# A change to a kernel

A Trainium2 kernel in raw Bass for eight cores. Each change is traced through the code before it is run; then its result is given, and at the end why.

## The inputs

From the reference program:

~~~python
D_MODEL = 1024
BATCH = 32
SEQ = 2048
DEPTH = 4
DEC_BATCH = 8
DEC_SEQ = 32
PAST_LEN = 2048
CHUNK = 64
N_MIXERS = 2
EXPAND = 2
E_A = EXPAND * D_MODEL
E_B = EXPAND * D_MODEL
CONV_W = 3
POOL_WINDOWS = (2, 4, 8, 16)
N_POOL_GROUPS = len(POOL_WINDOWS)
G_B = E_B // N_POOL_GROUPS
POOL_HIST = max(POOL_WINDOWS) - 1
P_DIM = 256
N_A = (DEPTH + 1) // 2
N_B = DEPTH // 2
EPS = 1e-6
kernel_name = "hybrid_conv_pool_stream_step"
def setup_inputs(seed: int = 0) -> dict:
    key = jax.random.key(seed)
    ks = jax.random.split(key, 20)
    f32 = jnp.float32
    nrm = lambda k, s, sc: jax.random.normal(k, s, f32) * sc
    return {
        "x_prompt": nrm(ks[0], (BATCH, SEQ, D_MODEL), 1.0),
        "x_sample": nrm(ks[1], (DEC_BATCH, DEC_SEQ, D_MODEL), 1.0),
        "state_conv": nrm(ks[2], (N_A, DEC_BATCH, CONV_W - 1, E_A), 1.0),
        "state_pool": nrm(ks[3], (N_B, DEC_BATCH, POOL_HIST, E_B), 1.0),
        "p_prompt": nrm(ks[4], (DEPTH, BATCH, SEQ, P_DIM), 1.0),
        "p_sample": nrm(ks[5], (DEPTH, DEC_BATCH, DEC_SEQ, P_DIM), 1.0),
        "norm_g": 1.0 + nrm(ks[6], (DEPTH, D_MODEL), 0.05),
        "w_in_a": nrm(ks[7], (N_A, D_MODEL, 4 * E_A), D_MODEL ** -0.5),
        "conv_w_a": nrm(ks[8], (N_A, CONV_W, E_A), CONV_W ** -0.5),
        "w_out_a": nrm(ks[9], (N_A, E_A, D_MODEL), 0.5 * E_A ** -0.5),
        "w_in_b": nrm(ks[10], (N_B, D_MODEL, 2 * E_B), D_MODEL ** -0.5),
        "w_grp_b": nrm(ks[11], (N_B, N_POOL_GROUPS, G_B, G_B), G_B ** -0.5),
        "scale_b": 1.0 + nrm(ks[12], (N_B, E_B), 0.1),
        "w_out_b": nrm(ks[13], (N_B, E_B, D_MODEL), 0.5 * E_B ** -0.5),
        "w_pe": nrm(ks[14], (DEPTH, P_DIM, D_MODEL), P_DIM ** -0.5),
        "w_pg": nrm(ks[15], (DEPTH, D_MODEL, D_MODEL), D_MODEL ** -0.5),
        "final_g": 1.0 + nrm(ks[16], (D_MODEL,), 0.05),
    }
~~~

## The kernel

This version passes the check below. Parts that the changes do not touch are left out, as marked.

~~~python
import numpy as np
import concourse.bass as bass
import concourse.mybir as mybir
from concourse.bass_utils import run_bass_kernel_spmd
F32 = mybir.dt.float32
BF16 = mybir.dt.bfloat16
AF = mybir.ActivationFunctionType
ALU = mybir.AluOpType
NCORE = 8
D = 1024
NC_D = 8
E = 2048
NC_E = 16
DEPTH = 4
SEQ = 2048
TP = 1024
TS = 32
# ... lines 18 to 24 stand in the diff
NROW = 8
STAGGER = True
WARM_A = 10
WARM_B = 18
C_G = 0
C_FG = 32
C_CW = 40
# ... lines 32 to 56 stand in the diff
        self.h = h
        self.n = 0
class Buf:
    __slots__ = ("w", "r")
    def __init__(self):
        self.w = None
        self.r = []
class Gen:
    ENG = ("pe", "act", "dve", "pool", "sp")
    def __init__(self, sem_handles):
        self.free_sems = list(sem_handles)
# ... lines 68 to 71 left out
    def new_sem(self):
        return Sem(self.free_sems.pop(0))
    def new_dma_sem(self):
        s = self.new_sem()
        self.dma_sems.append(s)
        return s
    def _wait(self, e, ev):
# ... lines 79 to 88 left out
        self.ops[e].append(("wait", s, v))
# ... lines 90 to 106 left out
    def emit(self, e, fn, reads=(), writes=(), inc=True):
        self._deps(e, reads, writes)
        s = self.prog[e]
        if inc:
            s.n += 1
            ev = (s, s.n)
            self.ops[e].append(("ins", fn, s, 1))
        else:
            ev = (s, s.n + 1)
            self.ops[e].append(("ins", fn, None, 0))
        self._mark(ev, reads, writes)
    def dma(self, q, out_ap, in_ap, sem, reads=(), writes=()):
        self._deps(q, reads, writes)
        if sem.n > 0:
            self._wait(q, (sem, sem.n))
        sem.n += 16
        ev = (sem, sem.n)
        self.ops[q].append(("ins", (lambda eng: eng.dma_start(out=out_ap, in_=in_ap)), sem, 16))
        self._mark(ev, reads, writes)
# ... lines 126 to 129 left out
    def replay(self, e, eng):
# ... lines 131 to 137 left out
    def mm(self, out, lhsT, rhs, start, stop, reads, writes, flag):
        self.emit("pe", (lambda t: t.matmul(out, lhsT, rhs, start=start, stop=stop)),
                  reads, writes, inc=flag)
    def act(self, out, in_, func, reads, writes, scale=None, bias=None):
        kw = {}
        if scale is not None:
            kw["scale"] = scale
        if bias is not None:
            kw["bias"] = bias
        self.emit("act", (lambda a: a.activation(out=out, in_=in_, func=func, **kw)), reads, writes)
    def tt(self, out, in0, in1, op, reads, writes):
        self.emit("dve", (lambda v: v.tensor_tensor(out=out, in0=in0, in1=in1, op=op)), reads, writes)
    def stt(self, out, in0, scalar, in1, op0, op1, reads, writes):
        self.emit("dve", (lambda v: v.scalar_tensor_tensor(out=out, in0=in0, scalar=scalar, in1=in1,
# ... lines 152 to 157 stand in the diff
    def __init__(self, T, x_src, p_src, y_dst, first, last, is_prompt, st_out):
        self.T = T
        self.x_src = x_src
        self.p_src = p_src
        self.y_dst = y_dst
        self.first = first
        self.last = last
        self.is_prompt = is_prompt
        self.st_out = st_out
        self.segs = [(s, min(512, T - s)) for s in range(0, T, 512)]
def build_program():
# ... lines 169 to 171 left out
    xs = dt("xs", [128, NC_D, TS], F32, kind="ExternalInput").ap()
    pp = dt("pp", [NTILE_P, DEPTH, 128, 2, TP], F32, kind="ExternalInput").ap()
    psm = dt("psm", [DEPTH, 128, 2, TS], F32, kind="ExternalInput").ap()
    sci = dt("sci", [128, 2, NC_E, 2], F32, kind="ExternalInput").ap()
    spi = dt("spi", [128, 2, NC_E, 15], F32, kind="ExternalInput").ap()
    cstd = dt("cst", [128, NCONST], F32, kind="ExternalInput").ap()
    wst = dt("wst", [128, WTOT], F32, kind="ExternalInput").ap()
# ... lines 179 to 188 stand in the diff
        BUF = [sb("bufA", [128, NC_E, TP], BF16), sb("bufB", [128, NC_E, TP], BF16)]
        Hf = [b_.bitcast(F32) for b_ in BUF]
        xb = sb("xb", [128, NC_D, TP], BF16)
        pb = sb("pb", [128, 2, 2, TP], BF16)
# ... lines 193 to 202 stand in the diff
        junk = sb("junk", [128, 512], BF16)
        SW = 64
        BUF_s = [sb("bufAs", [128, NC_E, SW], BF16), sb("bufBs", [128, NC_E, SW], BF16)]
        Hf_s = [b_.bitcast(F32) for b_ in BUF_s]
        xb_s = sb("xbs", [128, NC_D, SW], BF16)
# ... lines 208 to 217 stand in the diff
        xb_b = [[Buf(), Buf()] for _ in range(NC_D)]
        pb_b = [Buf(), Buf()]
# ... lines 220 to 229 stand in the diff
        junk_b = Buf()
        bank_b = [Buf() for _ in range(8)]
        s_w = [g.new_dma_sem() for _ in range(NSLOT)]
        s_x = [g.new_dma_sem() for _ in range(NC_D)]
        s_p = [g.new_dma_sem(), g.new_dma_sem()]
# ... lines 235 to 250 stand in the diff
        cxs.P = [[Buf() for _ in range(NC_D)] for _ in range(2)]
        cxs.xb, cxs.xb_b = xb_s, [[Buf(), Buf()] for _ in range(NC_D)]
# ... lines 253 to 262 stand in the diff
        def next_bank():
            b = state["bank"]
            while b in state["hold"]:
# ... lines 266 to 293 stand in the diff
            return tile.cx.Hf[tile.hb][:, 2 * c + si, 0:n]
        def hfull(tile, c):
            if tile.T == TP:
                return tile.cx.Hf[tile.hb][:, 2 * c:2 * c + 2, :]
            return tile.cx.Hf[tile.hb][:, 2 * c, 0:tile.T]
        def yv(tile, j, cs, n):
            return tile.cx.BUF[1 - tile.hb][:, j, cs:cs + n]
        def hB(tile, c):
            return tile.cx.P[tile.hb][c]
        def yB(tile, j):
            return tile.cx.P[1 - tile.hb][j // 2]
        def rr(tile, cs, n):
            return tile.cx.rows[:, 6 + tile.hb, cs:cs + n]
        def rrB(tile):
            return (tile.cx.row_b[6 + tile.hb][0], tile.cx.row_b[6 + tile.hb][1])
        g.dma("sp", cst[:, :], cstd, s_c, writes=(cst_b,))
        g.memset("dve", ones[:, :], 1.0, (ones_b,))
# ... lines 311 to 316 stand in the diff
            par = l % 2
            g.dma("pool", pb[:, par, :, 0:tile.T], tile.p_src[l], s_p[par], writes=(pb_b[par],))
        def load_x(tile, c):
            g.dma("sp", hfull(tile, c), tile.x_src[:, c], s_x[c], writes=(hB(tile, c),))
        def init_carries(tile):
            cp = tile.cpar
            if tile.is_prompt:
                for k in range(2):
                    g.memset("dve", cconv[:, cp, k, :, :], 0.0, (cconv_b[cp][k],))
# ... lines 326 to 332 stand in the diff
            return {"tile": tile, "banks": bks, "set": sset}
        def sq_idx(ss, c):
            return ss["set"] * 2 + (c % 2)
        def stats_act(ss, c):
            tile = ss["tile"]
            sq, sq_b = tile.cx.sq, tile.cx.sq_b
# ... lines 339 to 341 left out
        def stats_pe(ss, c):
# ... lines 343 to 345 left out
            for si, (cs, n) in enumerate(tile.segs):
                bk = ss["banks"][si]
# ... lines 348 to 355 left out
        def stats_pe_seg(ss, c, si):
# ... lines 357 to 360 left out
            bk = ss["banks"][si]
            g.mm(ps[:, bk, 0:n], ones[:, :], sq[:, qi, si, 0:n], c == 0, c == NC_D - 1,
                 (ones_b, sq_b[qi]), (bank_b[bk],), flag=True)
        def stats_end_seg(ss, si):
            tile = ss["tile"]
            rows, row_b = tile.cx.rows, tile.cx.row_b
            r4 = (row_b[4][0], row_b[4][1])
            cs, n = tile.segs[si]
            bk = ss["banks"][si]
# ... lines 370 to 373 left out
        def run_pending(nmax=None):
            jobs = state["pending"]
            k = len(jobs) if nmax is None else min(nmax, len(jobs))
            state["pending"] = jobs[k:]
            for jb in jobs[:k]:
                jb()
        def stag(tile):
            return STAGGER and len(tile.segs) == 2
        def stats_end(ss):
            tile = ss["tile"]
            rows, row_b = tile.cx.rows, tile.cx.row_b
            r4 = (row_b[4][0], row_b[4][1])
            for si, (cs, n) in enumerate(tile.segs):
                bk = ss["banks"][si]
# ... lines 388 to 410 left out
        def keep_warm(nmm):
# ... lines 412 to 414 left out
            for i in range(nmm):
                g.mm(ps[:, bk, 0:512], ones[:, :], junk[:, :], True, True, (ones_b, junk_b), (bank_b[bk],),
                     flag=(i == nmm - 1))
# ... lines 418 to 423 left out
        def mixer_a(tile, l, staggered):
            xb, xb_b = tile.cx.xb, tile.cx.xb_b
            rows, row_b = tile.cx.rows, tile.cx.row_b
            HALF = tile.cx.HALF
            k = l // 2
            T = tile.T
            cp = tile.cpar
# ... lines 431 to 438 left out
            def unit_a(j, si, s, kc_outer, hook=None):
# ... lines 440 to 446 left out
                bks = [next_bank() for _ in range(4)]
                if kc_outer:
                    order = [(wi, kc) for kc in range(NC_D) for wi in range(4)]
                else:
                    order = [(wi, kc) for wi in range(4) for kc in range(NC_D)]
# ... lines 452 to 457 left out
                bb, bc, bh, bz = bks
# ... lines 459 to 469 left out
                g.stt(acc, rows[:, vr, cs + 1:cs + 1 + n], cc(cw + 16), acc, ALU.mult, ALU.add,
                      vbufs + (cst_b, row_b[4][hp]), (row_b[4][hp],))
                g.stt(acc, rows[:, vr, cs + 2:cs + 2 + n], cc(cw + 32), acc, ALU.mult, ALU.add,
                      vbufs + (cst_b, row_b[4][hp]), (row_b[4][hp],))
                g.tt(yv(tile, j, cs, n), acc, gz, ALU.mult, (row_b[4][hp], row_b[5][hp]), (yB(tile, j),))
# ... lines 475 to 483 stand in the diff
                unit_a(1, 0, s1, False)
                unit_a(0, 1, s0, True)
                unit_a(1, 1, s1, False)
                carry(0)
                carry(1)
# ... lines 489 to 649 stand in the diff
                        bk = next_bank()
                        for kc in range(NC_E):
                            g.mm(ps[:, bk, 0:n], wr[:, s, (kc * 2 + m2) * 128:(kc * 2 + m2 + 1) * 128],
                                 yv(tile, kc, cs, n), kc == 0, kc == NC_E - 1,
                                 (wr_b[s], yB(tile, kc)), (bank_b[bk],), flag=(kc == NC_E - 1))
                        g.tt(hs(tile, m, si, n), ps[:, bk, 0:n], hs(tile, m, si, n), ALU.add,
                             (bank_b[bk], hB(tile, m)), (hB(tile, m),))
                        g.act(xb[:, m, cs:cs + n], hs(tile, m, si, n), AF.Copy, (hB(tile, m),), (xb_b[m][si],))
                yield
        def gate_unit(tile, l, m, si, spg, spe):
            xb, xb_b = tile.cx.xb, tile.cx.xb_b
            rows, row_b = tile.cx.rows, tile.cx.row_b
            pb, pb_b, s_p = tile.cx.pb, tile.cx.pb_b, tile.cx.s_p
            HALF = tile.cx.HALF
# ... lines 664 to 669 left out
            bg = next_bank()
# ... lines 671 to 677 left out
            for kc in range(2):
                g.mm(ps[:, be, 0:n], wr[:, spe, (kc * 8 + m) * 128:(kc * 8 + m + 1) * 128],
                     pb[:, par, kc, cs:cs + n], kc == 0, kc == 1,
                     (wr_b[spe], pb_b[par]), (bank_b[be],), flag=(kc == 1))
            gt = rows[:, 2, ho:ho + n]
            tv = rows[:, 3, ho:ho + n]
            g.act(gt, ps[:, bg, 0:n], AF.Sigmoid, (bank_b[bg],), (row_b[2][hp],))
            g.tt(tv, ps[:, be, 0:n], gt, ALU.mult, (bank_b[be], row_b[2][hp]), (row_b[3][hp],))
# ... lines 686 to 693 stand in the diff
            for idx, (si, m) in enumerate(units):
                gate_unit(tile, l, m, si, spg, spe)
                if idx >= 1:
                    a_si, a_m = units[idx - 1]
# ... lines 698 to 715 left out
            state["pending"] += [tail_a, tail_b]
        def gate(tile, l, nxt):
            xb, xb_b = tile.cx.xb, tile.cx.xb_b
            rows, row_b = tile.cx.rows, tile.cx.row_b
# ... lines 720 to 727 stand in the diff
                if nxt is not None and m == 4:
                    ssn = stats_begin(nxt, 1)
                for si, (cs, n) in enumerate(tile.segs):
                    u = tile.cx.unit
                    tile.cx.unit = u + 1
                    hp = u % 2
                    ho = hp * HALF
                    bg = next_bank()
# ... lines 736 to 775 left out
        def final_job(tile, c):
            def job():
                for si, (cs, n) in enumerate(tile.segs):
                    g.stt(hs(tile, c, si, n), hs(tile, c, si, n), cc(C_FG + c), rr(tile, cs, n),
                          ALU.mult, ALU.mult, (hB(tile, c), cst_b) + rrB(tile), (hB(tile, c),))
                g.dma("sp", tile.y_dst[:, c], hfull(tile, c), s_yo[c], reads=(hB(tile, c),))
# ... lines 782 to 803 stand in the diff
                for _ in gm:
                    pass
                return
            state["logging"] = True
            for _ in gm:
                state["replay"] = True
                while state["log"]:
                    next(gc)
                state["replay"] = False
            state["logging"] = False
# ... lines 814 to 820 stand in the diff
            init_carries(tile)
            load_p(tile, 0)
            ss0 = stats_begin(tile, 0)
            for c in range(NC_D):
# ... lines 825 to 829 left out
        for i, tile in enumerate(ptiles):
            nxt = ptiles[i + 1] if i + 1 < len(ptiles) else None
            co = smp if i == len(ptiles) - 1 else None
            mark("tile start")
            for l in range(DEPTH):
                stg = (l > 0) and stag(tile)
                if l > 0 and not stg:
                    norm_apply(tile, l)
                if co is not None and l > 0:
                    norm_apply(co, l)
                mark("L%d mixer" % l)
# ... lines 841 to 846 stand in the diff
                    load_p(tile, l + 1)
                    if co is not None:
                        load_p(co, l + 1)
# ... lines 850 to 856 stand in the diff
                        load_x(nxt, c)
                    if nxt.first:
                        init_carries(nxt)
                mark("L%d gate" % l)
                state["logging"] = co is not None
# ... lines 862 to 890 left out
        def _(t):
            g.replay("pe", t)
        @block.scalar
        def _(a):
            g.replay("act", a)
        @block.vector
        def _(v):
            g.replay("dve", v)
        @block.gpsimd
        def _(p):
            g.replay("pool", p)
        @block.sync
        def _(s):
            g.replay("sp", s)
    return nc
_CACHE = {}
MARKS = []
def _kc_split(W):
    K, M = W.shape
# ... lines 910 to 921 stand in the diff
            W = _kc_split(w_in_b[k]).reshape(128, 8, 2, 4, 4, 128)
            blk = W[:, :, 1, idx]
        elif kind == "bg":
            blk = _kc_split(w_grp_b[k][idx])
        elif kind == "out":
            Wo = w_out_a[k] if l % 2 == 0 else w_out_b[k]
            blk = _kc_split(Wo).reshape(128, 16, 4, 2, 128)[:, :, idx]
        elif kind == "pg":
# ... lines 930 to 936 stand in the diff
           w_in_a, conv_w_a, w_out_a, w_in_b, w_grp_b, scale_b, w_out_b, w_pe, w_pg, final_g):
    f = lambda a: np.asarray(a, dtype=np.float32)
    x_prompt, x_sample, state_conv, state_pool = f(x_prompt), f(x_sample), f(state_conv), f(state_pool)
    p_prompt, p_sample = f(p_prompt), f(p_sample)
# ... lines 941 to 945 left out
    cst = np.zeros((128, NCONST), np.float32)
# ... lines 947 to 952 left out
    for i in range(NCORE):
# ... lines 954 to 960 left out
        spi = state_pool[:, i].reshape(2, 15, NC_E, 128).transpose(3, 0, 2, 1)
# ... lines 962 to 972 left out
    pool_p = np.empty((2, 32, 15, E), np.float32)
    conv_s = np.empty((2, 8, 2, E), np.float32)
    pool_s = np.empty((2, 8, 15, E), np.float32)
    for i in range(NCORE):
        r = R[i]
        ypi = np.asarray(r["yp"]).reshape(4, 2, 128, NC_D, TP).transpose(0, 1, 4, 3, 2).reshape(4, SEQ, D)
        y_prompt[4 * i:4 * i + 4] = ypi
# ... lines 980 to 987 stand in the diff
~~~

## The check

Each version is built for the chip and then run in the instruction-level simulator with its race detector on. The run must end, and the outputs must be finite and agree with the reference within bounds. A version can fail by a data race, a semaphore race, a deadlock, NaN or inf, wrong values, a read of memory that it has not written, or a refusal by the build. The simulator fills memory that was never written with NaN and refuses most reads of bytes that still belong to an earlier tile.

## Change 1, to the kernel above

~~~diff
--- before.py
+++ after.py
@@ -18,7 +18,7 @@
 NTILE_P = 8
 EPS = 1e-6
 WINDOWS = (2, 4, 8, 16)
-NSLOT = 5
+NSLOT = 7
 WBLK = 4096
 ROWW = 1040
 HALF = 520
@@ -32,25 +32,33 @@
 C_SC = 136
 C_RC = 168
 NCONST = 184
-def block_schedule():
-    bl = []
+NLAST = 75
+def weight_blocks():
+    src, cac = [], []
     for l in range(DEPTH):
         if l % 2 == 0:
             for j in range(NC_E):
-                bl.append(("ain", l, j, 4096))
+                src.append(("ain", l, j, 4096))
         else:
-            for kind, g in (("bu", 0), ("bu", 1), ("bz", 0), ("bg", 0), ("bu", 2), ("bz", 1),
-                            ("bg", 1), ("bu", 3), ("bz", 2), ("bg", 2), ("bz", 3), ("bg", 3)):
-                bl.append((kind, l, g, 2048 if kind == "bg" else 4096))
+            for gi in range(4):
+                src += [("bT", l, gi, 4096), ("bg", l, gi, 2048), ("bz", l, gi, 4096), ("bw", l, gi, 4096)]
+                cac.append(("bu", l, gi, 4096))
         for mb in range(4):
-            bl.append(("out", l, mb, 4096))
+            src.append(("out", l, mb, 4096))
         for mb in range(2):
-            bl.append(("pg", l, mb, 4096))
-        bl.append(("pe", l, 0, 2048))
-    return bl
-SCHED = block_schedule()
-WOFF = np.concatenate([[0], np.cumsum([b[3] for b in SCHED])]).astype(np.int64)
-WTOT = int(WOFF[-1])
+            src.append(("pg", l, mb, 4096))
+        src.append(("pe", l, 0, 2048))
+    cac += [b for b in src if b[0] not in ("bT", "bg", "bw")]
+    return src, cac
+def offsets(blocks):
+    off, pos = {}, 0
+    for kind, l, idx, n in blocks:
+        off[(kind, l, idx)] = (pos, n)
+        pos += n
+    return off, pos
+SRC, CAC = weight_blocks()
+SOFF, WTOT = offsets(SRC)
+COFF, CTOT = offsets(CAC)
 class Sem:
     __slots__ = ("h", "n")
     def __init__(self, h):
@@ -152,6 +160,10 @@
                                                            op0=op0, op1=op1)), reads, writes)
     def recip(self, out, in_, reads, writes):
         self.emit("dve", (lambda v: v.reciprocal(out=out, in_=in_)), reads, writes)
+    def scan(self, out, d0, d1, init, reads, writes):
+        self.emit("dve", (lambda v: v.tensor_tensor_scan(out, d0, d1, init, ALU.add, ALU.subtract)), reads, writes)
+    def rsum(self, out, in_, reads, writes):
+        self.emit("dve", (lambda v: v.reduce_sum(out, in_, axis=mybir.AxisListType.X)), reads, writes)
     def memset(self, e, ap, val, writes):
         self.emit(e, (lambda v: v.memset(ap, val)), (), writes)
 class Tile:
@@ -179,10 +191,9 @@
     yp = dt("yp", [NTILE_P, 128, NC_D, 2, 512], F32, kind="ExternalOutput").ap()
     ys = dt("ys", [128, NC_D, TS], F32, kind="ExternalOutput").ap()
     cop = dt("cop", [4, 128, 2, NC_E, 2], F32, kind="ExternalOutput").ap()
-    pop = dt("pop", [4, 128, 2, NC_E, 15], F32, kind="ExternalOutput").ap()
+    pop = dt("pop", [128, 2, NC_E, NLAST], F32, kind="ExternalOutput").ap()
     cos = dt("cos", [128, 2, NC_E, 2], F32, kind="ExternalOutput").ap()
-    pos = dt("pos", [128, 2, NC_E, 15], F32, kind="ExternalOutput").ap()
-    wcache = dt("wcache", [128, WTOT], BF16, kind="Internal").ap()
+    wcache = dt("wcache", [128, CTOT], BF16, kind="Internal").ap()
     import contextlib
     with contextlib.ExitStack() as es:
         sb = lambda name, shape, dtp: es.enter_context(nc.sbuf_tensor(name, shape, dtp))
@@ -193,10 +204,13 @@
         wr = sb("wr", [128, NSLOT, WBLK], BF16)
         sq = sb("sq", [128, 4, 2, 512], BF16)
         rows = sb("rows", [128, NROW, ROWW], F32)
-        dbuf = sb("dbuf", [128, 2, 4, TP], BF16)
         cst = sb("cstt", [128, NCONST], F32)
         cconv = sb("cconv", [128, 2, 2, NC_E, 2], F32)
-        cpool = sb("cpool", [128, 2, 2, NC_E, 15], F32)
+        cpool = sb("cpool", [128, 3, 2, NC_E, 16], F32)
+        hsb = sb("hsb", [128, 2, NC_E, 15], BF16)
+        hlast = sb("hlast", [128, 2, NC_D, NLAST], BF16)
+        pst = sb("pst", [128, NC_E, NLAST], F32)
+        sini = sb("sini", [128, 2], F32)
         ones = sb("ones", [128, 128], BF16)
         epsb = sb("epsb", [128, 1], F32)
         fix = sb("fix", [128, 16], F32)
@@ -208,10 +222,9 @@
         pb_s = sb("pbs", [128, 2, 2, SW], BF16)
         sq_s = sb("sqs", [128, 4, 2, SW], BF16)
         rows_s = sb("rowss", [128, NROW, 2 * SW], F32)
-        dbuf_s = sb("dbufs", [128, 2, 4, SW], BF16)
         fix_s = sb("fixs", [128, 16], F32)
         ps = es.enter_context(nc.psum_tensor("ps", [128, 8, 512], F32))
-        sem_handles = [es.enter_context(nc.semaphore("s%d" % i)) for i in range(40)]
+        sem_handles = [es.enter_context(nc.semaphore("s%d" % i)) for i in range(48)]
         block = es.enter_context(nc.Block())
         g = Gen(sem_handles)
         P = [[Buf() for _ in range(NC_D)] for _ in range(2)]
@@ -220,10 +233,13 @@
         wr_b = [Buf() for _ in range(NSLOT)]
         sq_b = [Buf() for _ in range(4)]
         row_b = [[Buf(), Buf()] for _ in range(NROW)]
-        db_b = [Buf(), Buf()]
         cst_b = Buf()
         cconv_b = [[Buf(), Buf()], [Buf(), Buf()]]
-        cpool_b = [[Buf(), Buf()], [Buf(), Buf()]]
+        cpool_b = [[Buf(), Buf()] for _ in range(3)]
+        hsb_b = Buf()
+        hlast_b = [Buf(), Buf()]
+        pst_b = Buf()
+        sini_b = [Buf(), Buf()]
         ones_b = Buf()
         eps_b = Buf()
         fix_b = Buf()
@@ -235,16 +251,17 @@
         s_yo = [g.new_dma_sem() for _ in range(NC_D)]
         s_c = g.new_dma_sem()
         s_sti = [g.new_dma_sem(), g.new_dma_sem()]
+        s_pst = g.new_dma_sem()
         s_sto = [g.new_dma_sem(), g.new_dma_sem()]
         s_wb = [g.new_dma_sem() for _ in range(NSLOT)]
-        cache_b = [Buf() for _ in range(NSLOT)]
+        cache_b = {k: Buf() for k in COFF}
         class Cx:
             pass
         cxp = Cx()
         cxp.BUF, cxp.Hf, cxp.P = BUF, Hf, P
         cxp.xb, cxp.xb_b, cxp.pb, cxp.pb_b, cxp.s_p = xb, xb_b, pb, pb_b, s_p
         cxp.sq, cxp.sq_b, cxp.rows, cxp.row_b = sq, sq_b, rows, row_b
-        cxp.dbuf, cxp.db_b, cxp.fix, cxp.fix_b = dbuf, db_b, fix, fix_b
+        cxp.fix, cxp.fix_b = fix, fix_b
         cxp.HALF, cxp.unit = HALF, 0
         cxs = Cx()
         cxs.BUF, cxs.Hf = BUF_s, Hf_s
@@ -253,10 +270,10 @@
         cxs.pb, cxs.pb_b, cxs.s_p = pb_s, [Buf(), Buf()], [g.new_dma_sem(), g.new_dma_sem()]
         cxs.sq, cxs.sq_b = sq_s, [Buf() for _ in range(4)]
         cxs.rows, cxs.row_b = rows_s, [[Buf(), Buf()] for _ in range(NROW)]
-        cxs.dbuf, cxs.db_b, cxs.fix, cxs.fix_b = dbuf_s, [Buf(), Buf()], fix_s, Buf()
+        cxs.fix, cxs.fix_b = fix_s, Buf()
         cxs.HALF, cxs.unit = SW, 0
         state = {"bank": 0, "blk": 0, "hold": set(), "side": [], "pending": [],
-                 "log": [], "logging": False, "replay": False}
+                 "log": [], "logging": False, "replay": False, "cached": set()}
         def mark(label):
             MARKS.append((label, g.prog["pe"].n, g.prog["act"].n, g.prog["dve"].n,
                           sum(1 for o in g.ops["pe"] if o[0] == "ins")))
@@ -266,28 +283,75 @@
                 b = (b + 1) % 8
             state["bank"] = (b + 1) % 8
             return b
-        def next_block(kind):
+        def take_slot():
+            i = state["blk"]
+            state["blk"] = i + 1
+            return i % NSLOT
+        def next_block(kind, l, idx):
+            key = (kind, l, idx)
             if state["replay"]:
                 k_, s_ = state["log"].pop(0)
-                assert k_ == kind, (k_, kind)
+                assert k_ == key, (k_, key)
                 return s_
-            i = state["blk"]
-            state["blk"] = i + 1
-            bi = i % len(SCHED)
-            assert SCHED[bi][0] == kind, (SCHED[bi], kind)
-            s = i % NSLOT
-            n = SCHED[bi][3]
-            off = int(WOFF[bi])
-            if i < len(SCHED):
-                first_rd = tuple(P[0][c] for c in range(NC_D)) if i == 0 else ()
+            s = take_slot()
+            if key in state["cached"]:
+                off, n = COFF[key]
+                g.dma("pool", wr[:, s, 0:n], wcache[:, off:off + n], s_w[s], reads=(cache_b[key],),
+                      writes=(wr_b[s],))
+            else:
+                off, n = SOFF[key]
+                first_rd = tuple(P[0][c] for c in range(NC_D)) if state["blk"] == 1 else ()
                 g.dma("pool", wr[:, s, 0:n], wst[:, off:off + n], s_w[s], reads=first_rd, writes=(wr_b[s],))
-                g.dma("sp", wcache[:, off:off + n], wr[:, s, 0:n], s_wb[s], reads=(wr_b[s],), writes=(cache_b[s],))
-            else:
-                g.dma("pool", wr[:, s, 0:n], wcache[:, off:off + n], s_w[s], reads=(cache_b[bi % NSLOT],),
-                      writes=(wr_b[s],))
+                if key in COFF:
+                    to_cache(key, s)
             if state["logging"]:
-                state["log"].append((kind, s))
+                state["log"].append((key, s))
             return s
+        def to_cache(key, s):
+            off, n = COFF[key]
+            g.dma("sp", wcache[:, off:off + n], wr[:, s, 0:n], s_wb[s], reads=(wr_b[s],), writes=(cache_b[key],))
+            state["cached"].add(key)
+        def fold_group(l, gi):
+            k = l // 2
+            st = next_block("bT", l, gi)
+            sg = next_block("bg", l, gi)
+            s = take_slot()
+            for kc in range(NC_D):
+                bk = next_bank()
+                for c in range(4):
+                    g.mm(ps[:, bk, 0:512], wr[:, st, c * 1024 + kc * 128:c * 1024 + (kc + 1) * 128],
+                         wr[:, sg, c * 512:(c + 1) * 512], c == 0, c == 3,
+                         (wr_b[st], wr_b[sg]), (bank_b[bk],), flag=(c == 3))
+                g.act(wr[:, s, kc * 512:(kc + 1) * 512], ps[:, bk, 0:512], AF.Copy, (bank_b[bk],), (wr_b[s],))
+            bk = next_bank()
+            for jj in range(4):
+                for c in range(4):
+                    g.mm(ps[:, bk, jj * 16:jj * 16 + 15], wr[:, sg, c * 512 + jj * 128:c * 512 + (jj + 1) * 128],
+                         hsb[:, k, gi * 4 + c, :], c == 0, c == 3,
+                         (wr_b[sg], hsb_b), (bank_b[bk],), flag=(c == 3))
+            for jj in range(4):
+                g.act(cpool[:, 2, k, gi * 4 + jj, 1:16], ps[:, bk, jj * 16:jj * 16 + 15], AF.Copy, (bank_b[bk],),
+                      (cpool_b[2][k],))
+            to_cache(("bu", l, gi), s)
+            return s
+        def keep_last(tile, l):
+            k = l // 2
+            T = tile.T
+            rd = tuple(b for c in range(NC_D) for b in tile.cx.xb_b[c])
+            o = tile.lastpos * 15
+            g.act(hlast[:, k, :, o:o + 15], tile.cx.xb[:, :, T - 15:T], AF.Copy, rd, (hlast_b[k],))
+        def pool_states(l):
+            k = l // 2
+            for gi in range(4):
+                s = next_block("bw", l, gi)
+                bk = next_bank()
+                for jj in range(4):
+                    for kc in range(NC_D):
+                        g.mm(ps[:, bk, jj * NLAST:(jj + 1) * NLAST],
+                             wr[:, s, (kc * 4 + jj) * 128:(kc * 4 + jj + 1) * 128], hlast[:, k, kc, :],
+                             kc == 0, kc == NC_D - 1, (wr_b[s], hlast_b[k]), (bank_b[bk],), flag=(kc == NC_D - 1))
+                g.act(pst[:, gi * 4:gi * 4 + 4, :], ps[:, bk, 0:4 * NLAST], AF.Copy, (bank_b[bk],), (pst_b,))
+            g.dma("sp", pop[:, k, :, :], pst[:, :, :], s_pst, reads=(pst_b,))
         def cc(idx):
             return cst[:, idx:idx + 1]
         def hs(tile, c, si, n):
@@ -311,6 +375,8 @@
         g.memset("dve", epsb[:, :], EPS, (eps_b,))
         g.memset("dve", junk[:, :], 1.0, (junk_b,))
         g.memset("dve", rows[:, :, :], 0.0, [b for r in row_b for b in r])
+        g.memset("dve", cpool[:, :, :, :, :], 0.0, [b for p_ in cpool_b for b in p_])
+        g.dma("pool", hsb[:, :, :, :], spi, s_sti[1], writes=(hsb_b,))
         g.memset("dve", rows_s[:, :, :], 0.0, [b for r in cxs.row_b for b in r])
         def load_p(tile, l):
             pb, pb_b, s_p = tile.cx.pb, tile.cx.pb_b, tile.cx.s_p
@@ -326,7 +392,6 @@
                     g.memset("dve", cpool[:, cp, k, :, :], 0.0, (cpool_b[cp][k],))
             else:
                 g.dma("sp", cconv[:, cp, :, :, :], sci, s_sti[0], writes=(cconv_b[cp][0], cconv_b[cp][1]))
-                g.dma("sp", cpool[:, cp, :, :, :], spi, s_sti[1], writes=(cpool_b[cp][0], cpool_b[cp][1]))
         def stats_begin(tile, sset):
             bks = [next_bank() for _ in tile.segs]
             state["hold"] |= set(bks)
@@ -475,9 +540,9 @@
                 pop_side()
             j0 = 0
             if staggered or len(tile.segs) == 2:
-                s0 = next_block("ain")
+                s0 = next_block("ain", l, 0)
                 hist(0)
-                s1 = next_block("ain")
+                s1 = next_block("ain", l, 1)
                 hist(1)
                 unit_a(0, 0, s0, not staggered, hook=(lambda: run_pending(1)) if staggered else None)
                 run_pending()
@@ -489,161 +554,117 @@
                 j0 = 2
                 yield
             for j in range(j0, NC_E):
-                s = next_block("ain")
+                s = next_block("ain", l, j)
                 hist(j)
                 for si in range(len(tile.segs)):
                     unit_a(j, si, s, (not staggered) and j == 0 and si == 0)
                 carry(j)
                 yield
-        def mixer_b(tile, l, staggered):
+        def mixer_b(tile, l, staggered, fold):
             xb, xb_b = tile.cx.xb, tile.cx.xb_b
             rows, row_b = tile.cx.rows, tile.cx.row_b
-            dbuf, db_b, fix, fix_b = tile.cx.dbuf, tile.cx.db_b, tile.cx.fix, tile.cx.fix_b
+            fix, fix_b = tile.cx.fix, tile.cx.fix_b
             k = l // 2
             T = tile.T
-            EE = 16 + T
-            cp = tile.cpar
-            def u_prep(gi):
-                w = WINDOWS[gi]
-                s = next_block("bu")
-                dp = gi % 2
-                sa = (row_b[2][0], row_b[2][1])
-                sbb = (row_b[3][0], row_b[3][1])
-                def u_pe(jjs, kc_outer, pairs=None):
-                    if pairs is None:
-                        pairs = [(jj, si) for jj in jjs for si in range(len(tile.segs))]
-                    units = [(jj, tile.segs[si][0], tile.segs[si][1], next_bank(), si) for (jj, si) in pairs]
-                    if kc_outer:
-                        order = [(ui, kc) for si_ in range(len(tile.segs)) for kc in range(NC_D)
-                                 for ui in range(len(units)) if units[ui][4] == si_]
-                    else:
-                        order = [(ui, kc) for ui in range(len(units)) for kc in range(NC_D)]
-                    for ui, kc in order:
-                        jj, cs, n, bk, si = units[ui]
+            pc = tile.ppar
+            ns = len(tile.segs)
+            def proj_pe(s, jj, segs, kc_outer=False, banks=None):
+                out = {}
+                for si in segs:
+                    cs, n = tile.segs[si]
+                    bk = next_bank()
+                    out[si] = bk
+                    for kc in range(NC_D):
                         g.mm(ps[:, bk, 0:n], wr[:, s, (kc * 4 + jj) * 128:(kc * 4 + jj + 1) * 128],
                              xb[:, kc, cs:cs + n], kc == 0, kc == NC_D - 1,
                              (wr_b[s], xb_b[kc][si]), (bank_b[bk],), flag=(kc == NC_D - 1))
-                    return units
-                def u_cons(jj, units):
-                    j = gi * 4 + jj
-                    ur = j % 2
-                    ub = (row_b[ur][0], row_b[ur][1])
-                    g.act(rows[:, ur, 1:16], cpool[:, cp, k, j, :], AF.Copy, (cpool_b[cp][k],), ub)
-                    for (ujj, cs, n, bk, _si) in units:
-                        if ujj != jj:
-                            continue
-                        g.act(rows[:, ur, 16 + cs:16 + cs + n], ps[:, bk, 0:n], AF.Copy, (bank_b[bk],), ub)
-                        g.tt(rows[:, 2, 16 + cs:16 + cs + n], ps[:, bk, 0:n], rows[:, ur, 15 + cs:15 + cs + n],
-                             ALU.add, (bank_b[bk],) + ub, sa)
-                    if w >= 4:
-                        g.tt(rows[:, 2, 2:16], rows[:, ur, 2:16], rows[:, ur, 1:15], ALU.add, ub, sa)
-                        g.tt(rows[:, 3, 4:EE], rows[:, 2, 4:EE], rows[:, 2, 2:EE - 2], ALU.add, sa, sbb)
-                        S, Sb = 3, sbb
+                return out
+            def multi_pe(items, si):
+                cs, n = tile.segs[si]
+                bks = [next_bank() for _ in items]
+                for kc in range(NC_D):
+                    for (s, jj), bk in zip(items, bks):
+                        g.mm(ps[:, bk, 0:n], wr[:, s, (kc * 4 + jj) * 128:(kc * 4 + jj + 1) * 128],
+                             xb[:, kc, cs:cs + n], kc == 0, kc == NC_D - 1,
+                             (wr_b[s], xb_b[kc][si]), (bank_b[bk],), flag=(kc == NC_D - 1))
+                return bks
+            def rb(i):
+                return (row_b[i][0], row_b[i][1])
+            def u_cons(j, banks):
+                w = WINDOWS[j // 4]
+                ur = j % 2
+                dr = 2 + j % 2
+                ub, db = rb(ur), rb(dr)
+                if w > 2 or not (tile.is_prompt and tile.first):
+                    g.act(rows[:, ur, 0:16], cpool[:, pc, k, j, :], AF.Copy, (cpool_b[pc][k],), ub)
+                else:
+                    g.act(rows[:, ur, 15:16], cpool[:, pc, k, j, 15:16], AF.Copy, (cpool_b[pc][k],), ub)
+                for si, (cs, n) in enumerate(tile.segs):
+                    bk = banks[si]
+                    g.act(rows[:, ur, 16 + cs:16 + cs + n], ps[:, bk, 0:n], AF.Copy, (bank_b[bk],), ub)
+                u = rows[:, ur, 16:16 + T]
+                d = rows[:, dr, 16:16 + T]
+                if w == 2:
+                    g.tt(d, u, rows[:, ur, 15:15 + T], ALU.add, ub, db)
+                elif tile.is_prompt and tile.first:
+                    g.scan(d, u, rows[:, ur, 16 - w:16 - w + T], 0.0, ub, db)
+                else:
+                    i0 = sini[:, j % 2:j % 2 + 1]
+                    g.rsum(i0, rows[:, ur, 16 - w:16], ub, (sini_b[j % 2],))
+                    g.scan(d, u, rows[:, ur, 16 - w:16 - w + T], i0, ub + (sini_b[j % 2],), db)
+                if tile.is_prompt and tile.first:
+                    nf = w - 1
+                    g.tt(fix[:, 0:nf], rows[:, dr, 16:16 + nf], cst[:, C_RC:C_RC + nf], ALU.mult, db + (cst_b,),
+                         (fix_b,))
+                g.stt(d, d, 1.0 / w, u, ALU.mult, ALU.subtract, db + ub, db)
+                if tile.is_prompt and tile.first:
+                    g.tt(rows[:, dr, 16:16 + nf], fix[:, 0:nf], rows[:, ur, 16:16 + nf], ALU.subtract,
+                         (fix_b,) + ub, db)
+                if tile.is_prompt and not tile.last:
+                    g.act(cpool[:, pc, k, j, 1:16], rows[:, ur, T + 1:T + 16], AF.Copy, ub, (cpool_b[pc][k],))
+            def z_cons(j, banks):
+                zr = 4 + j % 2
+                dr = 2 + j % 2
+                for si, (cs, n) in enumerate(tile.segs):
+                    g.act(rows[:, zr, cs:cs + n], ps[:, banks[si], 0:n], AF.Silu, (bank_b[banks[si]],), rb(zr))
+                g.stt(yv(tile, j, 0, T), rows[:, dr, 16:16 + T], cc(C_SC + k * 16 + j), rows[:, zr, 0:T],
+                      ALU.mult, ALU.mult, rb(dr) + rb(zr) + (cst_b,), (yB(tile, j),))
+            folded = {}
+            if fold:
+                folded[0] = fold_group(l, 0)
+            for gi in range(4):
+                if fold:
+                    if gi < 3:
+                        folded[gi + 1] = fold_group(l, gi + 1)
+                    su = folded[gi]
+                else:
+                    su = next_block("bu", l, gi)
+                sz = next_block("bz", l, gi)
+                j = gi * 4
+                jj0 = 0
+                if gi == 0 and ns == 2:
+                    if staggered:
+                        b0 = [proj_pe(su, 0, [0])[0]]
+                        run_pending()
+                        b0 += multi_pe([(su, 1), (sz, 0)], 0)
                     else:
-                        S, Sb = 2, sa
-                    if w >= 8:
-                        g.tt(rows[:, 2, 8:EE], rows[:, 3, 8:EE], rows[:, 3, 4:EE - 4], ALU.add, sbb, sa)
-                        S, Sb = 2, sa
-                    if w >= 16:
-                        g.tt(rows[:, 3, 16:EE], rows[:, 2, 16:EE], rows[:, 2, 8:EE - 8], ALU.add, sa, sbb)
-                        S, Sb = 3, sbb
-                    g.stt(dbuf[:, dp, jj, 0:T], rows[:, S, 16:EE], 1.0 / w, rows[:, ur, 16:EE],
-                          ALU.mult, ALU.subtract, Sb + ub, (db_b[dp],))
-                    if tile.is_prompt and tile.first:
-                        nf = w - 1
-                        g.tt(fix[:, 0:nf], rows[:, S, 16:16 + nf], cst[:, C_RC:C_RC + nf], ALU.mult,
-                             Sb + (cst_b,), (fix_b,))
-                        g.tt(dbuf[:, dp, jj, 0:nf], fix[:, 0:nf], rows[:, ur, 16:16 + nf], ALU.subtract,
-                             (fix_b,) + ub, (db_b[dp],))
-                    g.act(cpool[:, cp, k, j, :], rows[:, ur, T + 1:T + 16], AF.Copy, ub, (cpool_b[cp][k],))
-                return u_pe, u_cons
-            def zm_prep(gi, zrows=None):
-                sz_ = next_block("bz")
-                sg = next_block("bg")
-                dp = gi % 2
-                def zrow(j):
-                    if zrows is not None:
-                        return zrows[j % 4]
-                    return 4 + (j % 2)
-                def zpart(jj):
-                    j = gi * 4 + jj
-                    zr = zrow(j)
-                    zb = (row_b[zr][0], row_b[zr][1])
-                    for si, (cs, n) in enumerate(tile.segs):
-                        bz = next_bank()
-                        for kc in range(NC_D):
-                            g.mm(ps[:, bz, 0:n], wr[:, sz_, (kc * 4 + jj) * 128:(kc * 4 + jj + 1) * 128],
-                                 xb[:, kc, cs:cs + n], kc == 0, kc == NC_D - 1,
-                                 (wr_b[sz_], xb_b[kc][si]), (bank_b[bz],), flag=(kc == NC_D - 1))
-                        g.act(rows[:, zr, cs:cs + n], ps[:, bz, 0:n], AF.Silu, (bank_b[bz],), zb)
-                def mpart(jj):
-                    j = gi * 4 + jj
-                    zr = zrow(j)
-                    zb = (row_b[zr][0], row_b[zr][1])
-                    for si, (cs, n) in enumerate(tile.segs):
-                        bm = next_bank()
-                        for kc in range(4):
-                            g.mm(ps[:, bm, 0:n], wr[:, sg, (kc * 4 + jj) * 128:(kc * 4 + jj + 1) * 128],
-                                 dbuf[:, dp, kc, cs:cs + n], kc == 0, kc == 3,
-                                 (wr_b[sg], db_b[dp]), (bank_b[bm],), flag=(kc == 3))
-                        g.stt(yv(tile, j, cs, n), ps[:, bm, 0:n], cc(C_SC + k * 16 + j), rows[:, zr, cs:cs + n],
-                              ALU.mult, ALU.mult, (bank_b[bm], cst_b) + zb, (yB(tile, j),))
-                def step(jj):
-                    zpart(jj)
-                    mpart(jj)
-                step.zpart = zpart
-                step.mpart = mpart
-                return step
-            mark("L%d u0" % l)
-            u_pe, u_cons = u_prep(0)
-            if staggered:
-                ua = u_pe(None, False, pairs=[(0, 0)])
-                run_pending()
-                ua = ua + u_pe(None, False, pairs=[(1, 0), (2, 0)])
-                ub_ = u_pe(None, True, pairs=[(0, 1), (1, 1), (2, 1)])
-                for jj in range(3):
-                    u_cons(jj, ua + ub_)
-                units = u_pe([3], False)
-                u_cons(3, units)
-            else:
-                units = u_pe([0, 1], True)
-                u_cons(0, units)
-                u_cons(1, units)
-                for jj in (2, 3):
-                    units = u_pe([jj], False)
-                    u_cons(jj, units)
-            yield
-            for gi in range(3):
-                mark("L%d u%d+zm%d" % (l, gi + 1, gi))
-                u_pe, u_cons = u_prep(gi + 1)
-                zstep = zm_prep(gi)
-                if gi == 0 and staggered:
-                    seq = [("u", 0), ("u", 1), ("z", 0), ("u", 2), ("z", 1), ("u", 3), ("z", 2), ("z", 3)]
-                else:
-                    seq = [(kind, jj) for jj in range(4) for kind in ("u", "z")]
-                for kind, jj in seq:
-                    if kind == "u":
-                        units = u_pe([jj], False)
-                        u_cons(jj, units)
-                    else:
-                        zstep(jj)
+                        b0 = multi_pe([(su, 0), (su, 1), (sz, 0)], 0)
+                    b1 = multi_pe([(su, 0), (su, 1), (sz, 0)], 1)
+                    u_cons(0, [b0[0], b1[0]])
+                    z_cons(0, [b0[2], b1[2]])
+                    u_cons(1, [b0[1], b1[1]])
+                    z_cons(1, proj_pe(sz, 1, range(ns)))
+                    jj0 = 2
+                if gi == 0 and tile.last:
+                    keep_last(tile, l)
+                for jj in range(jj0, 4):
+                    u_cons(j + jj, proj_pe(su, jj, range(ns)))
+                    z_cons(j + jj, proj_pe(sz, jj, range(ns)))
                 yield
-            mark("L%d zm3" % l)
-            spare = 6 + (1 - tile.hb)
-            zstep = zm_prep(3, zrows=[4, 5, spare, 4])
-            zstep.zpart(0)
-            zstep.zpart(1)
-            zstep.zpart(2)
-            zstep.mpart(0)
-            zstep.zpart(3)
-            zstep.mpart(1)
-            zstep.mpart(2)
-            zstep.mpart(3)
-            yield
-        def out_proj(tile):
+        def out_proj(tile, l):
             xb, xb_b = tile.cx.xb, tile.cx.xb_b
             for mb in range(4):
-                s = next_block("out")
+                s = next_block("out", l, mb)
                 for m2 in range(2):
                     m = mb * 2 + m2
                     for si, (cs, n) in enumerate(tile.segs):
@@ -686,8 +707,8 @@
             g.tt(hs(tile, m, si, n), hs(tile, m, si, n), tv, ALU.add,
                  (hB(tile, m), row_b[3][hp]), (hB(tile, m),))
         def gate_staggered(tile, l):
-            spg = [next_block("pg"), next_block("pg")]
-            spe = next_block("pe")
+            spg = [next_block("pg", l, 0), next_block("pg", l, 1)]
+            spe = next_block("pe", l, 0)
             ssc = stats_begin(tile, 0)
             units = [(si, m) for si in range(2) for m in range(NC_D)]
             naq = []
@@ -720,8 +741,8 @@
             pb, pb_b, s_p = tile.cx.pb, tile.cx.pb_b, tile.cx.s_p
             HALF = tile.cx.HALF
             par = l % 2
-            spg = [next_block("pg"), next_block("pg")]
-            spe = next_block("pe")
+            spg = [next_block("pg", l, 0), next_block("pg", l, 1)]
+            spe = next_block("pe", l, 0)
             ssc = stats_begin(tile, 0)
             ssn = None
             for m in range(NC_D):
@@ -782,22 +803,25 @@
             return job
         def state_out_job(tile):
             def job():
-                co, po = tile.st_out
+                co = tile.st_out
                 cp = tile.cpar
                 g.dma("sp", co, cconv[:, cp, :, :, :], s_sto[0], reads=(cconv_b[cp][0], cconv_b[cp][1]))
-                g.dma("sp", po, cpool[:, cp, :, :, :], s_sto[1], reads=(cpool_b[cp][0], cpool_b[cp][1]))
             return job
         ptiles = []
         for ti in range(NTILE_P):
             tl = Tile(TP, xp[ti], [pp[ti, l] for l in range(DEPTH)], yp[ti], ti % 2 == 0, ti % 2 == 1, True,
-                      (cop[ti // 2], pop[ti // 2]))
+                      cop[ti // 2])
             tl.hb = ti % 2
             tl.cpar = (ti // 2) % 2
+            tl.ppar = tl.cpar
+            tl.lastpos = ti // 2
             tl.cx = cxp
             ptiles.append(tl)
-        smp = Tile(TS, xs, [psm[l] for l in range(DEPTH)], ys, True, True, False, (cos, pos))
+        smp = Tile(TS, xs, [psm[l] for l in range(DEPTH)], ys, True, True, False, cos)
         smp.hb = 0
         smp.cpar = 0
+        smp.ppar = 2
+        smp.lastpos = 4
         smp.cx = cxs
         def run(gm, gc):
             if gc is None:
@@ -814,7 +838,7 @@
             for _ in gc:
                 raise AssertionError("co-tile generator out of sync")
         def mixer(tile, l, stg):
-            return mixer_a(tile, l, stg) if l % 2 == 0 else mixer_b(tile, l, stg)
+            return mixer_a(tile, l, stg) if l % 2 == 0 else mixer_b(tile, l, stg, tile is ptiles[0])
         def prep_tile(tile):
             for c in range(NC_D):
                 load_x(tile, c)
@@ -841,6 +865,8 @@
                 run(mixer(tile, l, stg), mixer(co, l, False) if co is not None else None)
                 assert not state["pending"]
                 flush_side()
+                if l % 2 == 1 and co is not None:
+                    pool_states(l)
                 if i == len(ptiles) - 2 and l == 0:
                     prep_tile(smp)
                 if l + 1 < DEPTH:
@@ -850,7 +876,7 @@
                 elif nxt is not None:
                     load_p(nxt, 0)
                 mark("L%d out" % l)
-                run(out_proj(tile), out_proj(co) if co is not None else None)
+                run(out_proj(tile, l), out_proj(co, l) if co is not None else None)
                 last_l = (l == DEPTH - 1)
                 if last_l and nxt is not None:
                     for c in range(NC_D):
@@ -910,12 +936,14 @@
     return W.reshape(K // 128, 128, M).transpose(1, 0, 2)
 def build_wstream(w_in_a, w_out_a, w_in_b, w_grp_b, w_out_b, w_pe, w_pg):
     out = np.empty((128, WTOT), dtype=np.float32)
-    for bi, (kind, l, idx, n) in enumerate(SCHED):
+    for kind, l, idx, n in SRC:
         k = l // 2
-        if kind == "ain":
+        if kind == "bT":
+            blk = _kc_split(np.ascontiguousarray(w_in_b[k][:, idx * 512:(idx + 1) * 512].T))
+        elif kind == "ain":
             W = _kc_split(w_in_a[k]).reshape(128, 8, 4, 16, 128)
             blk = W[:, :, :, idx, :]
-        elif kind == "bu":
+        elif kind == "bw":
             W = _kc_split(w_in_b[k]).reshape(128, 8, 2, 4, 4, 128)
             blk = W[:, :, 0, idx]
         elif kind == "bz":
@@ -930,7 +958,7 @@
             blk = _kc_split(w_pg[l]).reshape(128, 8, 2, 4, 128)[:, :, idx]
         elif kind == "pe":
             blk = _kc_split(w_pe[l])
-        o = int(WOFF[bi])
+        o = SOFF[(kind, l, idx)][0]
         out[:, o:o + n] = np.ascontiguousarray(blk).reshape(128, n)
     return out
 def kernel(x_prompt, x_sample, state_conv, state_pool, p_prompt, p_sample, norm_g,
@@ -980,8 +1008,8 @@
         y_sample[i] = np.asarray(r["ys"]).transpose(2, 1, 0).reshape(TS, D)
         cop = np.asarray(r["cop"])
         conv_p[:, 4 * i:4 * i + 4] = cop.transpose(2, 0, 4, 3, 1).reshape(2, 4, 2, E)
-        pop = np.asarray(r["pop"])
-        pool_p[:, 4 * i:4 * i + 4] = pop.transpose(2, 0, 4, 3, 1).reshape(2, 4, 15, E)
+        pop = np.asarray(r["pop"]).reshape(128, 2, NC_E, 5, 15)
+        pool_p[:, 4 * i:4 * i + 4] = pop[:, :, :, 0:4].transpose(1, 3, 4, 2, 0).reshape(2, 4, 15, E)
         conv_s[:, i] = np.asarray(r["cos"]).transpose(1, 3, 2, 0).reshape(2, 2, E)
-        pool_s[:, i] = np.asarray(r["pos"]).transpose(1, 3, 2, 0).reshape(2, 15, E)
+        pool_s[:, i] = pop[:, :, :, 4].transpose(1, 3, 2, 0).reshape(2, 15, E)
     return (y_prompt, y_sample, conv_p, pool_p, conv_s, pool_s)
~~~

### Trace

1. The diff, hunk by hunk.
- `NSLOT = 5` becomes 7, so `wr` gains two slots of 8192 bytes per partition.
- `block_schedule` is replaced by `weight_blocks`, with keyed offsets `SOFF`/`COFF`. New kinds are `bT` and `bw`; `bu` exists only in the cache.
- `Gen` gets `scan` and `rsum`.
- `pop` becomes [128, 2, 16, 75], `pos` goes, and `wcache` shrinks to `CTOT`.
- SBUF: `dbuf` and `dbuf_s` go. `cpool` grows, and `hsb`, `hlast`, `pst`, `sini` are new. Semaphore handles go from 40 to 48.
- `Buf` objects: `cache_b` is keyed, and `hsb_b`, `hlast_b`, `pst_b` and `sini_b` are new; `s_pst` is a new DMA semaphore.
- `next_block`, `take_slot`, `to_cache`, `fold_group`, `keep_last`, `pool_states` touch slots, banks, `cpool[2]`, `hlast`, `pst`.
- Set-up: memset of `cpool`, cast DMA of `spi` to `hsb`; the sample `cpool` load goes.
- `mixer_b` is rewritten. `out_proj` and the gates pass keys.
- Tiles get `ppar` and `lastpos`; the host side builds the new blocks and unpacks `pop`.

2. Folding algebra. `bT` is `_kc_split` of a [512, 1024] transpose, so `c * 1024 + kc * 128` picks rows e of chunk c and columns d of chunk kc. With `wr[:, sg, c * 512:(c + 1) * 512]`, four matmuls give (W_u W_g)[d, 512 outputs]. It is stored at `kc * 512`, which `proj_pe` reads as `(kc * 4 + jj) * 128`. The layouts agree. Pooling is linear along time and the group matrix acts on channels, so the exchange is valid.

3. Slots in the folding tile, counted relative to the first. Fold 0 takes 0, 1, 2; fold 1 takes 3, 4, 5; `bz` 0 takes 6. At gi=1, fold 2 takes 0, 1, 2. Does that overwrite `folded[0]` = 2 too early? Its matmuls were all emitted at gi=0, and the ACT write names `(wr_b[s],)`. `bz` 1 takes 3 while `folded[1]` = 5 lives. At gi=2, fold 3 takes 4, 5, 6, `folded[2]` = 2 and `bz` takes 0. At gi=3, `folded[3]` = 6 and `bz` takes 1. No live slot is lost.

4. Cache ordering. `to_cache` reads `wr_b[s]` and writes `cache_b[key]`; a later load has `reads=(cache_b[key],)`. Key ranges are disjoint. Reuse of `s_wb[s]` first passes through `self._wait(q, (sem, sem.n))`, so two increments of 16 never share a wait.

5. Banks. In the staggered start of group 0, one bank is taken, `run_pending()` runs, then two more and then three: six unread accumulations out of eight banks. Held banks are skipped by `while b in state["hold"]`. The history matmuls place four 15-column groups in one bank at columns 0, 16, 32, 48. Each group finishes before the next `start`, and clearing bits leaves earlier data, as the Trainium skill's PSUM page states. `pool_states` uses 4 × 75 = 300 columns, within 512.

6. Scan. The state is (u[t] + S) − u[t−w]. For w=16, t=0 it subtracts column 0, and `g.rsum(i0, rows[:, ur, 16 - w:16])` sums columns 0..15. Those were copied from `cpool[..., 0:16]`; column 0 comes from the set-up or `init_carries` memset. At t=0 the result is columns 1..16, the right window. Later, t=1023 subtracts column 1023 and leaves 1024..1039, all inside 1040. For a first tile, `init` 0.0 matches zero history. For w=2 only column 15 needs refreshing, and it is copied. The start-up correction reads `d` before the in-place `stt`, through `fix`.

7. Who writes the sample history? `hsb` is loaded by a GpSimd DMA, which may cast. `fold_group` writes `cpool[:, 2, k, gi*4+jj, 1:16]` during tile 0, and the sample reads it with `ppar = 2` in tile 7. Prompt carries use 0 or 1 and are zeroed in `init_carries`. `keep_last` fills positions 0, 15, 30, 45 on tiles 1, 3, 5, 7 and 60 for the sample, before `pool_states` runs. All 75 columns are written. The host reshape to (5, 15) matches.

8. Co-tile replay. For each group both tiles ask for `("bu", l, gi)` then `("bz", l, gi)`, with one yield per group; the log empties each time. `bw` is taken after `run` with logging off. This closes.

9. Semaphores. DMA: `s_w` 7, `s_x` 8, `s_p` 2, `s_yo` 8, `s_c` 1, `s_sti` 2, `s_pst` 1, `s_sto` 2, `s_wb` 7, sample `s_p` 2, in all 40. Four engine semaphores make 44 of 48.

10. SBUF space, in bytes per partition. Does the growth fit?
- `bufA`, `bufB`: 2 × 16 × 1024 × 2 = 65536
- `xb` 16384, total 81920; `pb` 8192, total 90112
- `wr` 7 × 4096 × 2 = 57344, total 147456
- `sq` 8192, total 155648; `rows` 8 × 1040 × 4 = 33280, total 188928
- `cst` 736, total 189664; `cconv` 512, total 190176
- `cpool` 3 × 2 × 16 × 16 × 4 = 6144, total 196320
- `hsb` 960, total 197280; `hlast` 2400, total 199680
- `pst` 16 × 75 × 4 = 4800, total 204480; `sini` 8, total 204488
- `ones` 256, `epsb` 4, `fix` 64, `junk` 1024, total 205836
- `bufAs`, `bufBs` 4096, total 209932; `xbs` 1024, total 210956
- `pbs` 512, total 211468; `sqs` 1024, total 212492
- `rowss` 8 × 128 × 4 = 4096, total 216588; `fixs` 64, total 216652.

11. The limit. The Trainium skill's SBUF page gives 224 KiB active less 16 KiB of descriptor scratch, about 208 KiB, that is 212992. The new total exceeds it by 3660 bytes before any padding. Check on the old code: 216652 − 16384 (two slots) + 16384 (`dbuf`) + 1024 (`dbufs`) − 2304 (`cpool` growth) − 8168 (new small tensors) = 207204, which fits by 5788. So the sum is consistent with a passing predecessor, and the removed `dbuf` pays only for the two slots. All tensors are opened in one `ExitStack` and live together, so nothing is shared. The `Hf` names are bitcasts and add nothing. The lines constructing `nc` are left out, so a changed scratch size cannot be seen.

12. Another builder question: `g.act(pst[:, gi * 4:gi * 4 + 4, :], ps[:, bk, 0:4 * NLAST], ...)` pairs a [128, 4, 75] output with a [128, 300] input. The element counts agree and the shapes do not. Whether the builder accepts that is not shown, so it decides nothing.

13. Weighing. The dataflow, slots, banks, carries and semaphores hold on the printed lines. The allocation is 3660 bytes over the usable partition, and it is met before any instruction runs. The shape mismatch would also fall at build time. The forecast is a refusal for lack of SBUF space, with doubt left only by the unseen construction of `nc`.

Verdict before the run: the build refuses it (chance of passing: 24 in 100).

### Result

The version was refused by the build.

~~~text
AssertionError: ran out of SBUF while allocating tensor rowss (dt.float32[128, 8, 128]); need 4096B, have 288B (base=229056, top=229344)
  line 971, in kernel: _CACHE["nc"] = build_program()
  line 224, in build_program: rows_s = sb("rowss", [128, NROW, 2 * SW], F32)
  line 199, in <lambda>: sb = lambda name, shape, dtp: es.enter_context(nc.sbuf_tensor(name, shape, dtp))
~~~

## Trying a fix

Steps 10 and 11 found it: `rowss` needs 4096 bytes, while base 229056 leaves 288 below top 229344. With `fixs`, another 3872 bytes are needed. Removing `pst` (4800) supplies them; rows 0 and 1 of `rows`, idle between mixers, can stage each group.

~~~diff
--- before.py
+++ after.py
@@ -192,5 +192,5 @@
     ys = dt("ys", [128, NC_D, TS], F32, kind="ExternalOutput").ap()
     cop = dt("cop", [4, 128, 2, NC_E, 2], F32, kind="ExternalOutput").ap()
-    pop = dt("pop", [128, 2, NC_E, NLAST], F32, kind="ExternalOutput").ap()
+    pop = dt("pop", [128, 2, 4, 4 * NLAST], F32, kind="ExternalOutput").ap()
     cos = dt("cos", [128, 2, NC_E, 2], F32, kind="ExternalOutput").ap()
     wcache = dt("wcache", [128, CTOT], BF16, kind="Internal").ap()
@@ -210,5 +210,4 @@
         hsb = sb("hsb", [128, 2, NC_E, 15], BF16)
         hlast = sb("hlast", [128, 2, NC_D, NLAST], BF16)
-        pst = sb("pst", [128, NC_E, NLAST], F32)
         sini = sb("sini", [128, 2], F32)
         ones = sb("ones", [128, 128], BF16)
@@ -239,5 +238,4 @@
         hsb_b = Buf()
         hlast_b = [Buf(), Buf()]
-        pst_b = Buf()
         sini_b = [Buf(), Buf()]
         ones_b = Buf()
@@ -351,6 +349,9 @@
                              wr[:, s, (kc * 4 + jj) * 128:(kc * 4 + jj + 1) * 128], hlast[:, k, kc, :],
                              kc == 0, kc == NC_D - 1, (wr_b[s], hlast_b[k]), (bank_b[bk],), flag=(kc == NC_D - 1))
-                g.act(pst[:, gi * 4:gi * 4 + 4, :], ps[:, bk, 0:4 * NLAST], AF.Copy, (bank_b[bk],), (pst_b,))
-            g.dma("sp", pop[:, k, :, :], pst[:, :, :], s_pst, reads=(pst_b,))
+                pr = gi % 2
+                po = 16 + (gi // 2) * 4 * NLAST
+                prb = (row_b[pr][0], row_b[pr][1])
+                g.act(rows[:, pr, po:po + 4 * NLAST], ps[:, bk, 0:4 * NLAST], AF.Copy, (bank_b[bk],), prb)
+                g.dma("sp", pop[:, k, gi, :], rows[:, pr, po:po + 4 * NLAST], s_pst, reads=prb)
         def cc(idx):
             return cst[:, idx:idx + 1]
~~~

The end of allocation falls from 233216 to 228416, 928 bytes below the top. Both row buffers are named, so later row writes wait for each DMA. Columns 16 to 615 fit, and the flattened `pop` keeps its memory order while curing the shape mismatch of step 12. No semaphore is added. The remaining risk is a hidden fault in folding, the scan or left-out lines, since no instruction of this version has run yet. Chance of passing: 77 in 100.

The patched version failed with a data race.

~~~text
RaceCondition: Single-core race (core 0)
WRITE(cpool) without proper synchronization with prior op WRITE(cpool) which is DVE instruction #5, but this WRITE is only synchronized with DVE instructions through #0.
Prior Instruction I-59871 : DVE Memset out=[dt.float32@cpool_set:[[1536, 128], [1, 1536]]] mode=Const constant=0  update:S[s2]++1
Current Instruction I-59874 : DVE Memset out=[dt.float32@cpool_set:[[1536, 128], [1, 256]]] mode=Const constant=0  update:S[s2]++1
~~~

### A second try, on top of the first

The first fault is gone: the build completes, and the run shows a race hidden by it. The added set-up memset writes all 1536 `cpool` columns as DVE instruction #5; `init_carries` rewrites the first 256, `cpool[:, 0, 0]`, with no intervening wait. The write list names that buffer, so the left-out lines of `_deps` or `_wait` likely drop this same-engine wait. A repair can avoid the double write. Only set 2 needs the set-up memset: `init_carries` clears all 16 columns of prompt sets 0 and 1. In `u_cons` too one engine writes the same bytes twice: the in-place `stt` writes `d`, then a `tt` overwrites its first `nf` columns. Its `fix_b` input precedes the `stt`, whereas the old order computed `fix` after it. As a precaution `db` is named as read too, beside the write list, which already names it.

~~~diff
--- before.py
+++ after.py
@@ -377,5 +377,5 @@
         g.memset("dve", junk[:, :], 1.0, (junk_b,))
         g.memset("dve", rows[:, :, :], 0.0, [b for r in row_b for b in r])
-        g.memset("dve", cpool[:, :, :, :, :], 0.0, [b for p_ in cpool_b for b in p_])
+        g.memset("dve", cpool[:, 2, :, :, :], 0.0, (cpool_b[2][0], cpool_b[2][1]))
         g.dma("pool", hsb[:, :, :, :], spi, s_sti[1], writes=(hsb_b,))
         g.memset("dve", rows_s[:, :, :], 0.0, [b for r in cxs.row_b for b in r])
@@ -621,5 +621,5 @@
                 if tile.is_prompt and tile.first:
                     g.tt(rows[:, dr, 16:16 + nf], fix[:, 0:nf], rows[:, ur, 16:16 + nf], ALU.subtract,
-                         (fix_b,) + ub, db)
+                         (fix_b,) + ub + db, db)
                 if tile.is_prompt and not tile.last:
                     g.act(cpool[:, pc, k, j, 1:16], rows[:, ur, T + 1:T + 16], AF.Copy, ub, (cpool_b[pc][k],))
~~~

The prompt and sample memsets become disjoint, and ACT waits for the sample memset before filling columns 1 to 15. Column 0 stays zero in all three sets. The correction `tt` waits for the in-place `stt`, an earlier DVE operation, so no cycle arises. Space and semaphore counts do not change. What remains is another same-engine hazard, a fault in the folding or scan instructions, or the numerical bounds. Chance of passing: 73 in 100.

The patched version passed the check.

The pass confirms that the space now fits and that the race is gone; the patched version was not run on a chip. The patch cures both faults and keeps the folding, the scan and the seven slots. One store per call of `pool_states` becomes four on `s_pst`, and later writes of rows 0 and 1 wait for them. That these rows are idle between mixers, and what drops the wait between the two memsets, rest on left-out lines. The `db` hunk was not tested alone. The two reported memsets both write 0.0, so their order could not change the stored values; what the run reports is the missing order, and the patch removes the double write itself.

## Why change 1 failed

Two rules decide the case. All SBUF tensors of one `ExitStack` are live together, so their sum must fit below the allocator's top; the Trainium skill's SBUF page gives 224 KiB less 16 KiB of scratch. Before the change there was room for that sum; `dbuf` pays only for the two new slots.

The second rule is the race detector's: two writes of the same SBUF bytes need a wait or an explicit drain between them, even on one engine. Before the change the set-up did not clear `cpool`, so the memset in `init_carries` had no unordered earlier write to meet. A wait that the second write makes for some other operand protects it only if that operand was produced after the first write. In the old `u_cons`, `fix` gave that cover.

On a chip. The build refuses this version, so no program exists and nothing reaches a chip.

The trace in hindsight. Steps 10 and 11 decided the refusal, and their sums hold: 216652 in total, 207204 for the older code, 3660 over before padding. The message implies 212 bytes more, from base, alignment and top. Step 11 left the construction of `nc` open; the message settles it, because the limit was not relaxed.

The race lay outside that forecast. Step 6 names both the set-up memset and the one in `init_carries` as sources of column 0 and does not ask what orders them; step 13's finding that the dataflow and carries hold is false for this pair. Step 6 also follows the correction through `fix` without asking what orders the in-place `stt` before the `tt` that overwrites its first `nf` columns. Step 4 leaned on the left-out body of `_wait`, and the second try had to infer `_deps` in the same way. Step 12's doubt about the [128, 4, 75] output stays unsettled: allocation stopped first, and the patched version writes a flat 300-column slice of `rows`. Step 13 nevertheless says that the mismatch would fall at build time, which nothing shown supports.

To carry over. When a change trades one buffer for more weight slots and several small tensors in a nearly full SBUF, add up every tensor per partition, and see whether a short-lived staging tensor can live in an existing tracked buffer. Then look for SBUF bytes that one engine now writes twice, and name the wait between the two writes.
